# A change to a kernel

A Trainium2 kernel in raw Bass. Each change is traced through the code before it is run; then its result is given, and at the end why.

## The inputs

From the reference program:

~~~python
D_MODEL = 1024
BATCH = 1
SEQ = 2048
DEPTH = 1
DEC_BATCH = 8
DEC_SEQ = 4
PAST_LEN = 16384
PAGE_SIZE = 128
HG_WIDTH = D_MODEL // 2
HG_DK = 128
HG_DV = 128
HG_HEADS = HG_WIDTH // HG_DK
HG_CHUNK = 64
CM_WIDTH = D_MODEL - HG_WIDTH
CM_GROUPS = 4
CM_GROUP_DIM = CM_WIDTH // CM_GROUPS
CM_CHUNK = 128
IN_WIDTH = 4 * HG_WIDTH + 2 * CM_WIDTH
N_MEM = 256
X_HEADS = 4
X_HEAD_DIM = D_MODEL // X_HEADS
D_FF = 4 * D_MODEL
EPS = 1e-6
kernel_name = "hybrid_hgrn2_gmlp_memxattn_step"
_drawn_inputs = setup_inputs
def setup_inputs(seed: int = 0) -> dict:
    key = jax.random.key(seed)
    ks = jax.random.split(key, 32)
    def nrm(k, shape, scale):
        return jax.random.normal(k, shape, jnp.float32) * scale
    def gain(k, shape):
        return 1.0 + 0.02 * jax.random.normal(k, shape, jnp.float32)
    return {
        "x_prompt": nrm(ks[0], (BATCH, SEQ, D_MODEL), 1.0),
        "x_sample": nrm(ks[1], (DEC_BATCH, DEC_SEQ, D_MODEL), 1.0),
        "mem_prompt": nrm(ks[2], (BATCH, N_MEM, D_MODEL), 1.0),
        "state_hgrn": nrm(ks[3], (DEPTH, DEC_BATCH, HG_HEADS, HG_DK, HG_DV), 0.3),
        "cache_mem_k": nrm(ks[4], (DEPTH, DEC_BATCH, N_MEM, X_HEADS, X_HEAD_DIM), 1.0),
        "cache_mem_v": nrm(ks[5], (DEPTH, DEC_BATCH, N_MEM, X_HEADS, X_HEAD_DIM), 1.0),
        "lb_param": nrm(ks[6], (DEPTH + 1, HG_WIDTH), 0.5),
        "g_mix": gain(ks[7], (DEPTH, D_MODEL)),
        "w_in": nrm(ks[8], (DEPTH, D_MODEL, IN_WIDTH), D_MODEL ** -0.5),
        "hg_norm_g": gain(ks[9], (DEPTH, HG_WIDTH)),
        "ln_v_g": gain(ks[10], (DEPTH, CM_WIDTH)),
        "ln_v_b": nrm(ks[11], (DEPTH, CM_WIDTH), 0.02),
        "w_s": nrm(ks[12], (DEPTH, CM_GROUPS, CM_CHUNK, CM_CHUNK), CM_CHUNK ** -0.5),
        "b_s": gain(ks[13], (DEPTH, CM_GROUPS, CM_CHUNK)),
        "w_out": nrm(ks[14], (DEPTH, D_MODEL, D_MODEL), D_MODEL ** -0.5),
        "g_cross": gain(ks[15], (DEPTH, D_MODEL)),
        "g_mem": gain(ks[16], (DEPTH, D_MODEL)),
        "w_cq": nrm(ks[17], (DEPTH, D_MODEL, D_MODEL), D_MODEL ** -0.5),
        "w_ck": nrm(ks[18], (DEPTH, D_MODEL, D_MODEL), D_MODEL ** -0.5),
        "w_cv": nrm(ks[19], (DEPTH, D_MODEL, D_MODEL), D_MODEL ** -0.5),
        "w_co": nrm(ks[20], (DEPTH, D_MODEL, D_MODEL), D_MODEL ** -0.5),
        "g_mlp": gain(ks[21], (DEPTH, D_MODEL)),
        "w_up": nrm(ks[22], (DEPTH, D_MODEL, D_FF), D_MODEL ** -0.5),
        "w_down": nrm(ks[23], (DEPTH, D_FF, D_MODEL), D_FF ** -0.5),
        "g_final": gain(ks[24], (D_MODEL,)),
    }
def setup_inputs(seed=0):
    import zlib
    import numpy as np
    out = dict(_drawn_inputs(seed))
    spreads = {}
    factors = {'hg_norm_g': 8.0,
     'ln_v_g': 7.622,
     'ln_v_b': 7.611,
     'b_s': 6.128,
     'g_cross': 8.0,
     'g_mem': 2.848,
     'g_mlp': 3.258,
     'g_final': 8.174}
    for name, (base, spread) in spreads.items():
        noise = np.random.default_rng([zlib.crc32(name.encode()), seed]).standard_normal(out[name].shape)
        drawn = base * np.exp(spread * noise) if base else spread * noise
        out[name] = __import__('jax').numpy.asarray(drawn.astype(out[name].dtype))
    for name, factor in factors.items():
        out[name] = (out[name] * factor).astype(out[name].dtype)
    return out
~~~

## The kernel

This version passes the check below. Parts that the changes do not touch are left out, as marked.

~~~python
import concourse.bass as bass
from concourse import mybir
from contextlib import ExitStack
F32 = mybir.dt.float32
F32R = mybir.dt.float32r
ACT = mybir.ActivationFunctionType
ALU = mybir.AluOpType
AX = mybir.AxisListType
P = 128
D = 1024
KD = D // P
SEQ = 2048
BT = 512
# ... lines 14 to 18 left out
NM = 256
MT = NM // P
XD = 256
DB, DS = 8, 4
NS = DB * DS
EPS = 1e-6
RING = 8
RAW = 4
# ... lines 27 to 30 left out
ATT_SCALE = XD ** -0.5
BLOCKS = ("first", "second", "third", "last")
# ... lines 33 to 39 stand in the diff
SLV = 3
KV = 3
S_WEIGHTS = ([("zqf", "w_in", 0, 0), ("zig", "w_in", 0, D), ("zuv", "w_in", 0, 2 * D), ("wo", "w_out", 0, 0),
# ... lines 43 to 62 left out
    return sum(per[p] for p in PHASES[:PHASES.index(phase)])
class Event:
    def __init__(self, sem, mem=0, block=0, last=None, step=1, prime=0, first=None):
        self.sem, self.step, self.prime = sem, step, prime
        self.names = {"mem": mem, "first": block if first is None else first, "second": block, "third": block,
                      "last": block if last is None else last}
        self.per = {k: v if isinstance(v, int) else len(v) for k, v in self.names.items()}
    def at(self, pos, i):
        if isinstance(i, (str, tuple)):
            i = self.names[pos].index(i)
        return (i + (before(self.per, pos) + 1)) * self.step + self.prime
class Links:
    def __init__(self, sem):
        self.sem, self.n = sem, 0
    def next(self):
        self.n += 1
        return self.n
def block_jobs(last):
    jobs = [(1, "zf"), (0, "zi"), (1, "zq"), (1, "kt"), (0, "zv"), (0, "zg")]
# ... lines 82 to 92 left out
    for i, job in enumerate(mlp):
        if not last and job in (("dn", 6, 1), ("dn", 7, 1)):
            jobs += [(1, ("n1", job[1] - 6))]
# ... lines 96 to 112 stand in the diff
def weight_tiles(job):
    name = job if isinstance(job, str) else job[0]
    if name in ("zf", "zq", "zi", "zg", "zv", "zu", "wo", "sc", "co", "up", "ck", "cv"):
# ... lines 116 to 119 left out
        self.sem, self.names, self.n = sem, names, 0
# ... lines 121 to 124 left out
class Jobs:
    def __init__(self):
        self.lists = {"mem": mem_jobs(), **{b: block_jobs(b == "last") for b in BLOCKS}}
        self.of, self.counts = {}, {}
        for phase, jobs in self.lists.items():
            tiles = done = 0
# ... lines 131 to 139 left out
def program(nc, I, O):
    jobs = Jobs()
    ctx = ExitStack()
    def sb(name, shape, dt=F32, stack=ctx):
        return stack.enter_context(nc.sbuf_tensor(name, shape, dt))
    def sem(name):
        return ctx.enter_context(nc.semaphore(name))
    def event(name, mem=0, block=0, last=None, step=1, prime=0, first=None):
        return Event(sem(name), mem, block, last, step, prime, first)
    w_pairs = nc.dram_tensor("w_pairs", [W_TILES["first"] * P, 2 * 512], F32).ap()
    with ctx:
# ... lines 151 to 156 left out
        w_raw = sb("w_raw", [P, RAW, 512])
        w_ring = sb("w_ring", [P, RING, 2, 512], F32R)
        w_hi, w_lo = w_ring[:, :, 0, :], w_ring[:, :, 1, :]
        zero = sb("zero", [P, 1])
# ... lines 161 to 170 left out
        gain = sb("gain", [P, D])
# ... lines 172 to 176 left out
        rstd = sb("rstd", [P, 37])
# ... lines 178 to 183 left out
        a_hi = sb("a_hi", [P, KD, BT], F32R)
        a_lo = sb("a_lo", [P, KD, BT], F32R)
        with ExitStack() as z:
            sb("below_xs0", [P, 2 * D], F32, z)
            xs0 = sb("xs0", [NS, D], F32, z)
            xns0 = sb("xns0", [NS, D], F32, z)
# ... lines 190 to 193 left out
        with ExitStack() as z:
            stage = [sb(f"stage{i}", [P, 2, 2, 512], F32R, z) for i in range(2)]
# ... lines 196 to 220 left out
        with ExitStack() as z:
# ... lines 222 to 224 left out
            xn = sb("xn", [P, TT, D], F32, z)
            nx = [sb(f"nx{i}", [P, D], F32, z) for i in range(2)]
        with ExitStack() as z:
            sb("below_junk", [P, 6 * D], F32, z)
            junk = sb("junk", [P, 2, D], F32, z)
# ... lines 230 to 235 stand in the diff
            vt_lo = sb("vt_lo", [P, KD, NM], F32R, z)
            kn = [sb(f"kn{i}", [P, MT, 512], F32, z) for i in range(2)]
            wq = sb("wq", [P, 4, D], F32, z)
            sb("mem_nx", [P, 2, D], F32, z)
            wt_hi = [sb(f"wt_hi{i}", [P, KD, P], F32R, z) for i in range(2)]
            wt_lo = [sb(f"wt_lo{i}", [P, KD, P], F32R, z) for i in range(2)]
            mem_raw = [sb(f"mem_raw{i}", [P, 4, 512], F32, z) for i in range(2)]
            ws_raw = sb("ws_raw", [P, H, P], F32, z)
            lbp = sb("lbp", [P, 2, H], F32, z)
# ... lines 245 to 272 left out
        with ExitStack() as z:
# ... lines 274 to 287 left out
            with ExitStack() as y:
                sb("below_s_all", [P, 4 * D], F32, y)
                s_all = sb("s_all", [P, DB, NM], F32, y)
        half = [ctx.enter_context(nc.psum_tensor(f"half{i}", [P, 4, 512], F32)) for i in range(2)]
        phases = ("mem", "second", "last")
        h0, h1, tl, dn = zip(*(jobs.counts[p] for p in phases))
        mem_in, consts_in = sem("mem_in"), sem("consts_in")
# ... lines 295 to 304 stand in the diff
        w_stored = [Event(sem(f"w_stored{i}"), 0, 0, step=16, prime=16, first=raw // RING) for i in range(RING)]
        w_pair_in = [Event(sem(f"w_pair_in{i}"), 0, tl[1] // RING, step=16, first=folded // RING) for i in range(RING)]
# ... lines 307 to 320 left out
        xn_ready = event("xn_ready", [("nm", t) for t in range(MT)] + n1_rows, halves + n1_rows + y_rows,
# ... lines 322 to 352 left out
        ws_transposed, lb_args, lb_exps, setup_ready = (
            sem(n) for n in ("ws_transposed", "lb_args", "lb_exps", "setup_ready"))
        kn_out = [sem(f"kn_out{i}") for i in range(2)]
        s_out = sem("s_out")
        act_sem, dve_sem = sem("act_chain"), sem("dve_chain")
# ... lines 358 to 363 left out
        def step(name):
            steps, = (x for x in (pe_s, act_s, dve_s) if name in x.names)
            return steps.sem, steps.names.index(name) + 1
        def own_columns(m):
            return m[:, :, :, 0:DS]
        def of_request(m, k, b):
# ... lines 370 to 376 stand in the diff
        def kv_loads(kind, r):
            order = [r % 2 for r in range(DB)] + [i for g in V_GROUPS for i in range(len(g))]
            n = r + (DB if kind == "v" else 0)
            return order[n], sum(i == order[n] for i in order[:n + 1])
        def head_rows(h):
            return slice(h * NS, h * NS + NS)
# ... lines 383 to 390 left out
        def out(pos, job):
            h, use, *_ = jobs.of[pos, job]
            return evacuated[h].sem, evacuated[h].at(pos, use)
        def evacuated_of(pos, job):
            return evacuated[jobs.of[pos, job][0]].sem
        def out_of(pos, job):
            return half[jobs.of[pos, job][0]]
# ... lines 398 to 412 left out
        def ring_half(g):
            return w_ring[:, 4 * (g % 2):4 * (g % 2) + 4]
        def raw_of(g):
            return g if g < 3 else (g - 3) % 2
        def raw_tiles(g):
            return w_raw if raw_of(g) == 2 else mem_raw[raw_of(g)]
        def raw_loads(g):
            return sum(raw_of(i) == raw_of(g) for i in range(g + 1))
        def ring_half_used(g):
# ... lines 422 to 433 stand in the diff
        n_consts = 8
        @block.sync
        def _(sp):
            sp.sem_inc(y_out.sem, y_out.prime)
            for dst, src in ((x[:, 0:MT, :], I["mem_prompt"][0].rearrange("(t p) d -> p t d", p=P)),
                             (ident[:], I["c_ident"]), (gain[:], I["g_mem"][0:1, :].broadcast_to([P, D]))):
# ... lines 440 to 458 left out
            def load(pos, i0, w, row0, col0, ks=range(KD)):
                for i, k in enumerate(ks):
                    if pos != "first":
                        sp.wait_ge(w_used.sem, w_used.at(pos, i0 + i) - RING)
                        load_pair(i0 + i)
                        continue
                    s = i % RAW
                    sp.wait_ge(w_split.sem, w_split.at(pos, split_index(i0 + i)) - RAW)
                    sp.dma_start(w_raw[:, s, :], w[row0 + k * P:row0 + k * P + P, col0:col0 + 512]
                                 ).then_inc(w_in[s].sem, 16)
                    if i0 + i >= RAW and not FOLD1 <= i0 + i < FOLD1 + RAW:
                        store_pair(i0 + i - RAW)
            def load_folded(pos, i0):
                if pos == "first" and i0 == FOLD0:
# ... lines 473 to 480 stand in the diff
                        sp.wait_ge(w_stored[i % RING].sem, w_stored[i % RING].at(pos, FOLD0 // RING - 1))
                    load_pair(i)
            def load_gain(g):
                sp.dma_start(gain[:], g.broadcast_to([P, D])).then_inc(gain_in.sem, 16)
            def load_nx(t, row):
                sp.dma_start(nx[t % 2][:], I["x_prompt"][0, row + t * P:row + t * P + P, :]
                           ).then_inc(nx_in[t % 2].sem, 16)
            def load_group(g):
                if g >= 3:
                    sp.wait_ge(mem_lo.sem, mem_lo.at(pos, g - 3 if g < 5 else g - 2))
# ... lines 491 to 497 left out
                sp.dma_start(dst, w).then_inc(mem_w_in[raw_of(g)], 16)
            def load_wq(k):
                if k >= 4:
                    sp.wait_ge(*done(pos, ("wq", k - 4)))
                sp.dma_start(wq[:, k % 4, :], I["w_cq"][0][k * P:k * P + P, :]).then_inc(wq_in[k % 4].sem, 16)
# ... lines 503 to 513 left out
            sp.wait_ge(*done(pos, ("nm", MT - 1)))
# ... lines 515 to 522 left out
            for k in range(KD):
                if k < 4:
                    load_wq(k + 4)
                store_folded(("mq", k))
                if k in (2, 4):
                    load_group(5 + k // 2)
            for g in range(8, GROUPS):
                load_group(g)
                if g == 9:
# ... lines 532 to 545 stand in the diff
                        sp.wait_ge(xn_ready.sem, xn_ready.at(pos, -1))
                        load_gain(I["g_cross"][0:1, :])
                if pos == "first":
                    first_sample_loads()
                load(pos, 6 * KD, I["w_out"][0], 0, 0, (4, 5, 6, 7, 0, 1, 2, 3))
# ... lines 551 to 556 left out
                sp.wait_ge(xn_ready.sem, xn_ready.at(pos, ("n2", 1)))
# ... lines 558 to 566 left out
                sp.wait_ge(xn_ready.sem, xn_ready.at(pos, ("n3", 1)))
# ... lines 568 to 574 left out
                for t in (2, 3) if not last else ():
                    sp.wait_ge(xn_ready.sem, xn_ready.at(pos, ("n1", t - 2)))
                    load_nx(t, row + BT)
                load(pos, 27 * KD + 4, I["w_down"][0], FF - 512, 512, range(4))
                if not last:
                    sp.wait_ge(xn_ready.sem, xn_ready.at(pos, ("n1", TT - 1)))
# ... lines 581 to 655 left out
                sp.wait_ge(w_split.sem, w_split.at("first", split_index(i)))
                store_pair(i)
            for s in range(RING):
                sp.wait_ge(w_stored[s].sem, w_stored[s].at("first", raw // RING - 1))
# ... lines 660 to 663 left out
            for t in range(TT):
                sp.wait_ge(xn_ready.sem, xn_ready.at(last_block, ("y", t)))
                sp.wait_ge(y_left, t + 1)
                r = SEQ - BT + t * P
                sp.dma_start(O[0][0, r:r + P, :], xn[:, t, :]).then_inc(y_out.sem, 16)
# ... lines 669 to 671 left out
        def _(pool):
            pool.sem_inc(w_split.sem, RAW)
            nc.gpsimd.memset(zero[:], 0.0).then_inc(w_rounded, 1)
            pool.wait_ge(w_rounded, 1)
            def split(g, k, skipped):
                n, s = skipped * FOLD0, k % RAW
                pool.wait_ge(w_stored[k].sem, g * 16 + (n // RING * 16 + 16))
                pool.wait_ge(w_in[s].sem, g * (16 * RING // RAW) + (n // RAW * 16 + 16 * (k // RAW + 1)))
                pool.wait_ge(w_used.sem, g * RING + (W_TILES["mem"] + skipped * FOLD1 + k + 1))
                nc.gpsimd.tensor_tensor(w_hi[:, k, :], w_raw[:, s, :], zero[:].to_broadcast([P, 512]),
                                        ALU.add).then_inc(w_rounded, 1)
                pool.wait_ge(w_rounded, g * RING + (n + k + 2))
                nc.gpsimd.tensor_tensor(w_lo[:, k, :], w_raw[:, s, :], w_hi[:, k, :].bitcast(F32),
                                        ALU.subtract).then_inc(w_split.sem, 1)
            for s in range(RING):
                pool.sem_inc(w_stored[s].sem, 16)
            with pool.Fori(0, FOLD0 // RING) as g:
                for k in range(RING):
                    if k % 4 == 0:
                        pool.wait_ge(*done("mem", ("nv", 5 if k == 0 else 7)))
# ... lines 692 to 696 left out
        def _(pe):
            pe.sem_inc(w_used.sem, RING)
            for h in range(2):
                pe.sem_inc(evacuated[h].sem, 1)
            def begin(pos, job, needs=(), back=1):
                h, use, *_ = jobs.of[pos, job]
                last = {h: use - back}
                for j in needs:
                    hj, uj, *_ = jobs.of[pos, j]
                    last[hj] = max(last.get(hj, uj), uj)
                for hj, uj in sorted(last.items()):
                    pe.wait_ge(evacuated[hj].sem, evacuated[hj].at(pos, uj))
                return half[h]
            def gemm(pos, job, kind, hi, lo, tiles=4, needs=(), ks=range(KD), turns=None, after=None):
                tiles_in, t0 = weight_tiles(job), jobs.of[pos, job][2]
                ks = list(ks)[:tiles_in]
                turns = range(tiles_in) if turns is None else turns
# ... lines 714 to 720 stand in the diff
                    else:
                        n = t0 + i - (FOLD0 if pos == "first" else 0)
                        pe.wait_ge(w_pair_in[s].sem, w_pair_in[s].at(pos, n // RING))
                    for j in range(tiles):
                        if i == 0 and after is not None:
                            if j == 0:
                                pe.wait_ge(lo_half_ready.sem, lo_half_ready.at(pos, after))
                            if j == 2:
                                pe.wait_ge(*out(pos, after))
                        c = slice(j * P, j * P + P)
                        if kind == "T":
                            parts = ((w_lo[:, s, c], hi[:, k, :]), (w_hi[:, s, c], lo[:, k, :]),
                                     (w_hi[:, s, c], hi[:, k, :]))
                        else:
                            parts = ((lo[:, k, c], w_hi[:, s, :]), (hi[:, k, c], w_lo[:, s, :]),
                                     (hi[:, k, c], w_hi[:, s, :]))
                        for q, (l, r) in enumerate(parts):
                            m = nc.tensor.matmul(ps[:, j, :], l, r, start=(i == 0 and q == 0),
                                                 stop=(i == tiles_in - 1 and q == 2))
                    m.then_inc(w_used.sem, 1)
# ... lines 741 to 752 left out
            def rows_transposed(pos, p):
                pe.wait_ge(xn_ready.sem, xn_ready.at(pos, ("n1", 2 * p + 1)))
                transposes(pos, ("n1", p), [xn[:, t, k * P:k * P + P] for t in (2 * p, 2 * p + 1) for k in range(KD)])
            def half_transposed(pos, tag, c):
                pe.wait_ge(xn_ready.sem, xn_ready.at(pos, (tag, c)))
                transposes(pos, (tag, c), [xg[c][:, t, k * P:k * P + P] for k in range(4) for t in range(TT)])
            def to_columns(name, ps, tiles):
                for i, t in enumerate(tiles):
                    m = nc.tensor.transpose(ps[:, i * NS:i * NS + NS], t, ident[0:NS, 0:NS])
                m.then_inc(pe_s.did(name), 1)
# ... lines 763 to 784 stand in the diff
                                  i == 2 * h, i == 2 * h + 1)
                m.then_inc(pe_done.sem, 1)
# ... lines 787 to 793 stand in the diff
                    for i in range(2):
                        v = slice(mt * P, mt * P + P)
# ... lines 796 to 826 stand in the diff
                ps = levels_of(pos, u)
# ... lines 828 to 871 left out
            def block_products(pos, last):
# ... lines 873 to 882 left out
                keys_to_rows(begin(pos, "kt"), 0).then_inc(pe_done.sem, 1)
# ... lines 884 to 1081 left out
                    to_columns("n2", ps[:, 1, :], tiles_of(xns))
# ... lines 1083 to 1127 left out
                    to_columns("n3", ps[:, 1, :], tiles_of(xns))
# ... lines 1129 to 1143 left out
        def _(act):
# ... lines 1145 to 1150 left out
            def rsqrt(pos, tag, n):
# ... lines 1152 to 1156 left out
                nc.scalar.activation(y0[:, c], lnv[:, c], ACT.Exp, scale=-0.5).then_inc(rstd0_ready.sem, 1)
            def squares(tag, tiles, junk):
                for i, t in enumerate(tiles):
                    ins = nc.scalar.activation(junk[i], t, ACT.Square, accum_out=ss[:, stat(tag) + i:stat(tag) + i + 1])
                ins.then_inc(ssq_ready.sem, 1)
# ... lines 1162 to 1168 left out
            def round_hi(pos, job, dst, src, scale=1.0):
                act.wait_ge(*done(pos, job))
                nc.scalar.activation(dst, src, ACT.Copy, scale=scale).then_inc(hi_ready.sem, 1)
# ... lines 1172 to 1176 left out
            def n1_squares(pos, p):
                t = 2 * p
                tables("natural_log_exp_and_others")
                act.wait_ge(nx_in[0].sem, nx_in[0].at(pos, p))
                squares("n1" + "ab"[p], [nx[0][:]], [xn[:, t, :]])
                rsqrt(pos, "n1" + "ab"[p], 2)
# ... lines 1183 to 1187 left out
            def split_hi(g):
                act.wait_ge(mem_w_in[raw_of(g)], 16 * raw_loads(g))
                if g >= 2:
                    act.wait_ge(*ring_half_used(g))
                nc.scalar.copy(ring_half(g)[:, :, 0, :], raw_tiles(g)[:]).then_inc(mem_hi.sem, 1)
            def rows_out(name, c):
# ... lines 1194 to 1200 stand in the diff
            def features_hi(name, c, dst):
                round_hi(pos, (name, c), dst[:, 4 * c:4 * c + 4, :], feature_tiles(out_of(pos, (name, c)), NM))
            def staged_hi(job, scale=1.0):
                tile, stored, n = staged(job)
# ... lines 1205 to 1224 stand in the diff
                else:
                    staged_hi(("mq", k), ATT_SCALE)
                if (name, k) in (("mq", 1), ("mq", 3)):
                    split_hi(4 + k // 2)
            split_hi(6)
            n1_squares(pos, 0)
# ... lines 1231 to 1245 stand in the diff
                act.wait_ge(out_done, 32)
            def sample_scalar(pos, e):
                ps = half[other_half(pos, e)]
# ... lines 1249 to 1255 left out
                if (pos, e) == ("first", 2):
# ... lines 1257 to 1265 left out
                    nc.scalar.activation(dec_s[:], dec_s[:], ACT.Exp, scale=-1.0).then_inc(act_s.did("decays"), 1)
# ... lines 1267 to 1270 left out
                    nc.scalar.copy(kd_s[:], ps[:, 2, 0:P]).then_inc(act_s.did("kd_rows"), 1)
# ... lines 1272 to 1279 left out
                if (pos, e) == ("first", 4):
                    act.wait_ge(*step("o"))
                    nc.scalar.copy(o_s[:], ps[:, 0, 0:P]).then_inc(act_s.did("o_rows"), 1)
# ... lines 1283 to 1289 left out
                if pos == "second" and 3 <= e <= 6:
                    for i in range(2):
                        r = 2 * (e - 3) + i
                        act.wait_ge(*step(f"kt{r}"))
                        nc.scalar.copy(kts[i][:, 0:4, :], keys_part(ps, 0)).then_inc(act_s.did(f"kts{r}_0"), 1)
# ... lines 1295 to 1307 left out
                if (pos, e) == ("third", 1):
                    act.wait_ge(*step("pv0"))
                    nc.scalar.copy(ca[:], ps[:, 0, 0:XD]).then_inc(act_s.did("ca0"), 1)
# ... lines 1311 to 1316 left out
            def block_scalar(pos, b, last):
                def decays(u):
# ... lines 1319 to 1325 left out
                    nc.scalar.activation(lvl[u % 2][:], lvl[u % 2][:], ACT.Exp).then_inc(decays_ready.sem, 1)
                def rows_of(ps, b):
                    return ps[:, b // 2, (b % 2) * 2 * P:(b % 2) * 2 * P + 2 * P].rearrange("p (j c) -> p j c", c=P)
                def unit_out(u):
# ... lines 1330 to 1336 left out
                    nc.scalar.copy(added[u % 2][:], rows_of(ps, 2))
                    nc.scalar.copy(vv[:, c, 2 * p * P:2 * p * P + 2 * P], ps[:, 0, 0:2 * P]
                                   ).then_inc(evacuated_of(pos, ("out", u)), 1)
                    act.wait_ge(*out(pos, ("out", u)))
                    for j in range(2):
                        i = 2 * p + j
                        ins = nc.scalar.activation(osq[:, j, :], vv[:, c, i * P:i * P + P], ACT.Square,
# ... lines 1344 to 1351 stand in the diff
                nc.scalar.activation(by_head(bn[:, 1]), zf, ACT.Sigmoid).then_inc(evacuated_of(pos, "zf"), 1)
                tables("natural_log_exp_and_others")
                act.wait_ge(*out(pos, "zf"))
                for h in range(H):
                    ins = nc.scalar.activation(bn[:, 1, :, h, :], bn[:, 1, :, h, :], ACT.Ln, scale=oml[:, h:h + 1],
# ... lines 1357 to 1359 left out
                nc.scalar.copy(vv[:], out_of(pos, "zi")[:]).then_inc(evacuated_of(pos, "zi"), 1)
# ... lines 1361 to 1367 left out
                nc.scalar.copy(kdt[:], rows_of(out_of(pos, "kt"), 3)).then_inc(evacuated_of(pos, "kt"), 1)
                for u in range(UNITS):
                    if u + 2 < UNITS and u != SWAP:
                        decays(u + 2)
                    for at, name, dst in ((0, "zv", vn), (SWAP, "zg", gate), (6, "zu", uu)):
                        if u == at:
                            tables("sigmoid_and_others" if name == "zg" else "gelu_apprx_tanh_and_others")
                            act.wait_ge(*done(pos, name))
                            nc.scalar.activation(dst[:], out_of(pos, name)[:], ACT.Sigmoid if name == "zg" else
                                                 ACT.Gelu_apprx_tanh).then_inc(evacuated_of(pos, name), 1)
# ... lines 1378 to 1397 left out
                def exps(g, t):
                    act.wait_ge(max_ready.sem, max_ready.at(pos, g * TT + t))
                    ps = out_of(pos, ("sc", g))
                    for j in range(2):
                        h = 2 * g + j
                        ins = nc.scalar.activation(pp[:, t, h * NM:h * NM + NM], ps[:, t, j * NM:j * NM + NM], ACT.Exp,
                                                   scale=rstd[:, stat("n2") + t:stat("n2") + t + 1],
                                                   bias=mx[:, t, h:h + 1], accum_out=psums[:, t, h:h + 1])
                    ins.then_inc(evacuated_of(pos, ("sc", g)) if t == TT - 1 else exp_ready.sem, 1)
# ... lines 1407 to 1414 left out
                def relu_square(e):
# ... lines 1416 to 1418 left out
                    nc.scalar.activation(relu[:], out_of(pos, ("up", e))[:], ACT.Relu).then_inc(relu_ready.sem, 1)
# ... lines 1420 to 1456 left out
                for t in range(TT):
                    act.wait_ge(xn_ready.sem, xn_ready.at(pos, ("y", t)))
                    act.dma_start(O[0][0, b * BT + t * P:b * BT + t * P + P, :], xn[:, t, :]).then_inc(y_out.sem, 16)
# ... lines 1460 to 1462 left out
        def _(dve):
# ... lines 1464 to 1481 left out
            def rest_lo(pos, job, dst, hi, src, scale=None):
                dve.wait_ge(hi_ready.sem, hi_ready.at(pos, job))
                if scale is None:
                    ins = nc.vector.tensor_tensor(dst, src, hi.bitcast(F32), ALU.subtract)
                else:
                    ins = nc.vector.scalar_tensor_tensor(dst, src, scale, hi.bitcast(F32), ALU.mult, ALU.subtract)
                ins.then_inc(evacuated_of(pos, job), 1)
            def rest_lo_halves(pos, job, dst, hi):
                for a, ready in ((0, hi_half_ready), (2, hi_ready)):
                    dve.wait_ge(ready.sem, ready.at(pos, job))
                    nc.vector.tensor_tensor(dst[:, a:a + 2, :], out_of(pos, job)[:, a:a + 2, :],
                                            hi[:, a:a + 2, :].bitcast(F32), ALU.subtract
                                            ).then_inc(lo_half_ready.sem if a == 0 else evacuated_of(pos, job), 1)
            def mean_squares(pos, tag, n, tiles, junk):
                for i, t in enumerate(tiles):
                    c = stat(tag) + n - len(tiles) + i
                    ins = nc.vector.tensor_tensor_reduce(out=junk[i], in0=t, in1=t, scale=1.0, scalar=0.0,
                                                         op0=ALU.mult, op1=ALU.add, accum_out=ss[:, c:c + 1])
                ins.then_inc(dve_sem, 1)
                dve.wait_ge(dve_sem, link.next())
                dve.wait_ge(ssq_ready.sem, ssq_ready.at(pos, tag))
                newton(pos, tag, n, 1.0 / D)
            def scaled_row(tag, i, dst, src):
# ... lines 1505 to 1518 stand in the diff
            pos = "mem"
            dve.wait_ge(mem_in, 48)
# ... lines 1521 to 1541 left out
            def columns(job, name, ps, n=KD, dst=xt):
                dve.wait_ge(*step(job))
                nc.vector.tensor_copy(dst[:, 0:n, :], ps[:, 0:n * NS].rearrange(
                    "p (k s) -> p k s", s=NS)).then_inc(dve_s.did(name), 1)
            stats_s = (ss_s, var_s, y0_s, yt_s, rstd_s)
            def split_lo(g):
# ... lines 1548 to 1567 stand in the diff
                rows = slice(g * GROUP, g * GROUP + GROUP)
                for i in (slice(0, 3), slice(4, 7, 2)):
                    nc.vector.tensor_copy(masks[rows, i, 0:GROUP], masks[rows, i, rows])
            nc.vector.tensor_tensor(masks[:, 3], masks[:, 7], masks[:, 5], ALU.subtract)
            nc.vector.tensor_tensor(lbm[:], lbp[:, 0, :], lbp[:, 1, :], ALU.max).then_inc(dve_sem, 1)
            dve.wait_ge(dve_sem, link.next())
            for r in range(2):
                ins = nc.vector.tensor_tensor(lbp[:, r, :], lbp[:, r, :], lbm[:], ALU.subtract)
            ins.then_inc(lb_args, 1)
            for g in range(2, 4):
                split_lo(g)
# ... lines 1579 to 1586 stand in the diff
            nc.vector.reciprocal(lbm[:], lbm[:]).then_inc(lb_exps, 1)
            dve.wait_ge(lb_exps, 3)
# ... lines 1589 to 1619 stand in the diff
                return t.rearrange("p h (b t) -> p (h b) t", t=DS)
            def quadrant(ps, c, p):
# ... lines 1622 to 1656 left out
            def sample_vector(pos, e):
# ... lines 1658 to 1665 left out
                if (pos, e) == ("first", 2):
# ... lines 1667 to 1677 left out
                    nc.vector.tensor_tensor(requests(dec_s[:, SLV]), lf[:, :, DS - 1:DS].to_broadcast(
                        [P, H * DB, DS]), lf, ALU.subtract).then_inc(dve_s.did("args"), 1)
# ... lines 1680 to 2011 left out
                    nc.vector.tensor_tensor(relu[:], relu[:], out_of(pos, ("up", e))[:], ALU.mult
                                            ).then_inc(sq_ready.sem, 1)
# ... lines 2014 to 2101 left out
    arrays, I = {}, {}
# ... lines 2103 to 2105 left out
        I[name] = nc.dram_tensor(f"in_{name}", a.shape, _mybir.dt.from_np(a.dtype), kind="ExternalInput").ap()
# ... lines 2107 to 2110 left out
~~~

## The check

Each version is built for the chip and then run in the instruction-level simulator with its race detector on. The run must end, and the outputs must be finite and agree with the reference within bounds. A version can fail by a data race, a semaphore race, a deadlock, NaN or inf, wrong values, a read of memory that it has not written, or a refusal by the build. The simulator fills memory that was never written with NaN and refuses most reads of bytes that still belong to an earlier tile. The race detector takes semaphore waits and drains, with what follows from them, as order. Queue order serves between TensorE's matmuls and transposes, except in the row-tile case below; on another engine it does not order a compute instruction's write after an earlier compute instruction's read, whatever the distance. It also counts as data races, when nothing orders them, two engines on one PSUM bank and 32-partition quadrant, reads included; two matmuls from different row tiles of one tiling mode into one bank and quadrant; and two Pool instructions in which different Q7 cores both read or both write the same 16 partitions, the cores being counted from each operand's start partition. A wait on an engine's compute instruction covers its earlier compute instructions. Most reads of SBUF or PSUM bytes last written under another tensor's name are refused, padding included.

## Change 1, to the kernel above

~~~diff
--- before.py
+++ after.py
@@ -33,7 +33,9 @@
 W_TILES = {"mem": 4 * KD, **{b: 28 * KD for b in BLOCKS}}
 FOLD0, FOLD1 = 8 * KD, 12 * KD
 GROUPS = 12
-ROWS_AT = {3: 1, 6: 0}
+ROWS_AT = {4: 1, 6: 0}
+STORES = (6, 6, 2, 2)
+WARM = 20
 SWAP = 4
 FILL = (5, 3, 2, 3, 2, 4, 3, 2)
 SG = NS + DS
@@ -96,17 +98,19 @@
         jobs += [(i % 2, job)]
     return jobs
 def fold_order():
-    jobs = [("wq", 0)]
+    jobs = []
     for k in range(KD):
         jobs += ([("wq", k + 1)] if k + 1 < KD else []) + [("mq", k)]
     return jobs
 def mem_jobs():
-    jobs = [(c, (name, c)) for name in ("nm", "ck", "ckt") for c in range(2)]
+    jobs = [(c, ("nm", c)) for c in range(2)] + [(0, ("ck", 0)), (0, ("wq", 0)), (1, ("ck", 1))]
+    jobs += [(c, ("ckt", c)) for c in range(2)]
     jobs += [(0 if name == "wq" else 1, (name, k)) for name, k in fold_order()]
-    jobs += [(c, (name, c)) for name in ("cv", "cvt") for c in range(2)]
+    jobs += [(0, ("cv", 0)), (1, ("cv", 1)), (0, ("cvt", 0))]
     for j in range(KD):
         jobs += [(1, ("n1", ROWS_AT[j]))] if j in ROWS_AT else []
         jobs += [(0, ("nv", j))]
+        jobs += [(1, ("cvt", 1))] if j == 1 else []
     return jobs
 def split_index(i):
     return i if i < FOLD0 else i - (FOLD1 - FOLD0)
@@ -230,6 +234,8 @@
             sb("below_xg", [P, 2 * D], F32, z)
             xg = [sb(f"xg{i}", [P, TT, 512], F32, z) for i in range(2)]
         with ExitStack() as z:
+            with ExitStack() as y:
+                stage += [sb(f"stage{i}", [P, 2, 2, 512], F32R, y) for i in (2, 3)]
             kt_hi = sb("kt_hi", [P, KD, NM], F32R, z)
             kt_lo = sb("kt_lo", [P, KD, NM], F32R, z)
             vt_hi = sb("vt_hi", [P, KD, NM], F32R, z)
@@ -295,10 +301,11 @@
         folded = FOLD1 - FOLD0
         raw = tl[1] - folded
         mem_w_in = [sem(f"mem_w_in{i}") for i in range(3)]
+        nm_rstd, ring_quarter_hi, ring_quarter = sem("nm_rstd"), sem("ring_quarter_hi"), sem("ring_quarter")
         mem_hi = event("mem_hi", GROUPS)
         mem_lo = event("mem_lo", GROUPS)
         wq_in = [event(f"wq_in{i}", 2, step=16) for i in range(4)]
-        m_stored = [event(f"m_stored{i}", KD, step=16) for i in range(2)]
+        m_stored = [event(f"m_stored{i}", n, step=16) for i, n in enumerate(STORES)]
         w_in = [Event(sem(f"w_in{i}"), 0, 0, step=16, first=raw // RAW) for i in range(RAW)]
         w_rounded = sem("w_rounded")
         w_split = event("w_split", 0, 0, prime=RAW, first=raw)
@@ -370,7 +377,7 @@
             return m[:, k].rearrange("p b s -> p (b s)")[:, b * NS:b * NS + NS]
         last_block = "last"
         def stat(tag):
-            return {"nm": 28, "n1a": 28, "n1b": 30, "y": 32, "ya": 32, "yb": 34, "ln": 16, "oa": 0, "ob": 12, "n2": 20, "n3": 24}[tag]
+            return {"nm": 32, "n1a": 28, "n1b": 30, "y": 32, "ya": 32, "yb": 34, "ln": 16, "oa": 0, "ob": 12, "n2": 20, "n3": 24}[tag]
         SQ = slice(0, NS)
         def keys_part(ps, part):
             return ps[:, 2 * part:2 * part + 2, :].rearrange("p a (i m) -> p (a i) m", m=NM)
@@ -422,12 +429,17 @@
             if g >= GROUPS - 2:
                 return done("mem", ("nv", 1 if g == GROUPS - 2 else 3))
             return w_used.sem, w_used.at("mem", 4 * g - 5)
+        def first_bank(job):
+            name, k = job
+            return 2 * ((k + 1) % 2) if name == "mq" or job == ("wq", 0) else 2 * (k % 2)
         def folded_banks(pos, job):
-            b0 = 2 * (job[1] % 2)
+            b0 = first_bank(job)
             return out_of(pos, job)[:, b0:b0 + 2, :]
         def staged(job):
-            n = job[1] // 2 + (KD // 2 if job[0] == "nv" else 0)
-            return stage[job[1] % 2], m_stored[job[1] % 2], n
+            name, k = job
+            if name == "mq":
+                return stage[k % 2], m_stored[k % 2], k // 2
+            return stage[k % 4], m_stored[k % 4], k // 4 + (KD // 2 if k % 4 < 2 else 0)
         def feature_tiles(ps, width=P):
             return ps[:, 0:2, :].rearrange("p a (k c) -> p (a k) c", c=width)
         block = ctx.enter_context(nc.Block())
@@ -473,8 +485,8 @@
                     for i in range(FOLD0 - RAW, FOLD0):
                         sp.wait_ge(w_split.sem, w_split.at(pos, i))
                         store_pair(i)
-                    for m in m_stored:
-                        sp.wait_ge(m.sem, m.at("mem", KD - 1))
+                    for m, n in zip(m_stored, STORES):
+                        sp.wait_ge(m.sem, m.at("mem", n - 1))
                 for i in range(i0, i0 + KD):
                     sp.wait_ge(w_used.sem, w_used.at(pos, i) - RING)
                     if pos == "first" and i0 == FOLD0:
@@ -532,14 +544,16 @@
                     for t in (2, 3):
                         sp.wait_ge(xn_ready.sem, xn_ready.at(pos, ("n1", t - 2)))
                         load_nx(t, 0)
-            load("first", 0, I["w_in"][0], 0, 512, range(4))
+                    load("first", 0, I["w_in"][0], 0, 512, range(4))
             for j in range(KD):
                 store_folded(("nv", j))
+                if j in (5, 6):
+                    load("first", j - 1, I["w_in"][0], 0, 512, range(j - 1, j))
             def block_loads(pos, row, last):
                 w_in_ = I["w_in"][0]
                 for i, c in enumerate((512, 1024, 0, 2560, 1536, 2048)):
                     if i == 0 and pos == "first":
-                        load(pos, 4, w_in_, 0, c, range(4, 8))
+                        load(pos, 6, w_in_, 0, c, range(6, 8))
                     else:
                         load(pos, i * KD, w_in_, 0, c)
                     if i == 2:
@@ -714,7 +728,9 @@
                 ps = begin(pos, job, needs) if turns[0] == 0 and after is None else out_of(pos, job)
                 for i in turns:
                     k, s = ks[i], (t0 + i) % RING
-                    if pos == "mem":
+                    if pos == "mem" and (job, i) in ((("ck", 0), 0), (("ck", 0), 1)):
+                        pe.wait_ge(ring_quarter, 1)
+                    elif pos == "mem":
                         pe.wait_ge(mem_lo.sem, mem_lo.at(pos, (t0 + i) // 4))
                     elif pos == "first" and not FOLD0 <= t0 < FOLD1:
                         pe.wait_ge(w_split.sem, w_split.at(pos, split_index(t0 + i)))
@@ -763,22 +779,26 @@
             def tiles_of(t, n=KD):
                 return [t[:, k * P:k * P + P] for k in range(n)]
             pos = "mem"
+            pe.wait_ge(w_rounded, 1)
+            for i in range(WARM):
+                nc.tensor.matmul(half[1][:, 3, 0:P], zero[:].to_broadcast([P, P]), zero[:].to_broadcast([P, P]),
+                                 start=True, stop=True)
             pe.wait_ge(mem_in, 48)
             for t in range(MT):
                 pe.wait_ge(xn_ready.sem, xn_ready.at(pos, ("nm", t)))
                 transposes(pos, ("nm", t), [xn[:, t, k * P:k * P + P] for k in range(KD)])
-            for c in range(2):
-                gemm(pos, ("ck", c), "M", a_hi, a_lo, MT, needs=[("nm", MT - 1)])
             def rows_to_features(job, needs):
                 transposes(pos, job, [kn[job[1]][:, t, j * P:j * P + P] for j in range(4) for t in range(MT)], needs)
             def query_weight(k):
                 pe.wait_ge(wq_in[k % 4].sem, wq_in[k % 4].at(pos, k // 4))
                 transposes(pos, ("wq", k), [wq[:, k % 4, i * P:i * P + P] for i in range(KD)],
-                           back=1 if k == 0 else 2, bank0=2 * (k % 2))
+                           back=2, bank0=first_bank(("wq", k)))
             def key_product(k):
-                begin(pos, ("mq", k), needs=[("wq", k)], back=1 if k == 0 else 2)
+                begin(pos, ("mq", k), needs=[("wq", k)], back=2)
                 ps = folded_banks(pos, ("mq", k))
                 for h in range(H):
+                    if k == 0 and h % 2 == 0:
+                        pe.wait_ge(*out(pos, ("ckt", h // 2)))
                     for i in (2 * h, 2 * h + 1):
                         m = three(ps[:, h // 2, (h % 2) * NM:(h % 2) * NM + NM],
                                   (wt_hi[k % 2][:, i, :], wt_lo[k % 2][:, i, :]), (kt_hi[:, i, :], kt_lo[:, i, :]),
@@ -787,7 +807,7 @@
             def value_product(j):
                 h, mt = divmod(j, 2)
                 pe.wait_ge(mem_lo.sem, mem_lo.at(pos, 8 + h))
-                begin(pos, ("nv", j), needs=[("cvt", 1)], back=1 if j == 0 else 2)
+                begin(pos, ("nv", j), needs=[("cvt", j // 4)], back=1 if j == 0 else 2)
                 ps = folded_banks(pos, ("nv", j))
                 w = ring_half(8 + h)
                 for c in range(2):
@@ -796,31 +816,35 @@
                         m = three(ps[:, c, :], (vt_hi[:, 2 * h + i, v], vt_lo[:, 2 * h + i, v]),
                                   (w[:, 2 * i + c, 0, :], w[:, 2 * i + c, 1, :]), i == 0, i == 1)
                 m.then_inc(pe_done.sem, 1)
+            gemm(pos, ("ck", 0), "M", a_hi, a_lo, MT, needs=[("nm", MT - 1)])
+            query_weight(0)
+            gemm(pos, ("ck", 1), "M", a_hi, a_lo, MT)
+            pe.wait_ge(*step("xn1"))
+            to_columns("n1", half[1][:, 3, :], tiles_of(xns0))
             for c in range(2):
                 rows_to_features(("ckt", c), [("ck", c)])
             for name, k in fold_order():
                 if name == "wq":
                     query_weight(k)
-                    if k == 1:
-                        pe.wait_ge(*step("xn1"))
-                        to_columns("n1", half[1][:, 3, :], tiles_of(xns0))
                 else:
-                    if k == 1:
+                    if k == 0:
                         pe.wait_ge(*step("xt1"))
                     key_product(k)
-            for c in range(2):
-                gemm(pos, ("cv", c), "M", a_hi, a_lo, MT)
+            gemm(pos, ("cv", 0), "M", a_hi, a_lo, MT)
+            gemm(pos, ("cv", 1), "M", a_hi, a_lo, MT, turns=range(4))
+            rows_to_features(("cvt", 0), [("cv", 0)])
+            gemm(pos, ("cv", 1), "M", a_hi, a_lo, MT, turns=range(4, 8))
             pe.wait_ge(consts_in, 16 * n_consts)
             for g in range(H):
                 m = nc.tensor.transpose(half[1][:, 3, g * P:g * P + P], ws_raw[:, g, :], ident[:])
             m.then_inc(ws_transposed, 1)
-            for c in range(2):
-                rows_to_features(("cvt", c), [("cv", c)])
-            pe.wait_ge(setup_ready, 1)
             for j in range(KD):
                 if j in ROWS_AT:
+                    pe.wait_ge(setup_ready, 1)
                     rows_transposed(pos, ROWS_AT[j])
                 value_product(j)
+                if j == 1:
+                    rows_to_features(("cvt", 1), [("cv", 1)])
             def within_chunk(pos, u):
                 c, p = divmod(u, 2)
                 pe.wait_ge(scaled_ready.sem, scaled_ready.at(pos, u))
@@ -1194,7 +1218,11 @@
                 act.wait_ge(*done(pos, (name, c)))
                 if name == "cv":
                     act.wait_ge(kn_out[c], 16)
-                nc.scalar.copy(kn[c][:], out_of(pos, (name, c))[:, 0:MT, :]).then_inc(evacuated_of(pos, (name, c)), 1)
+                act.wait_ge(nm_rstd, 1)
+                for t in range(MT):
+                    ins = nc.scalar.activation(kn[c][:, t, :], out_of(pos, (name, c))[:, t, :], ACT.Copy,
+                                               scale=rstd[:, stat("nm") + t:stat("nm") + t + 1])
+                ins.then_inc(evacuated_of(pos, (name, c)), 1)
                 act.wait_ge(*out(pos, (name, c)))
                 act.dma_start(O[4 if name == "ck" else 5][0, 0].rearrange("(t p) h d -> p t (h d)", p=P)[
                     :, :, c * 512:c * 512 + 512], kn[c][:]).then_inc(kn_out[c], 16)
@@ -1205,20 +1233,25 @@
                 if n:
                     act.wait_ge(stored.sem, stored.at(pos, n - 1))
                 round_hi(pos, job, tile[:, :, 0, :], folded_banks(pos, job), scale)
-            squares("nm", [x[:, 0, :]], [xn[:, 0, :]])
+            squares("nm", [x[:, 0, :]], [junk[:, 0, :]])
+            for t, signal in ((0, ring_quarter_hi), (1, mem_hi.sem)):
+                round_hi(pos, ("nm", t), a_hi[:, :, t * P:t * P + P], feature_tiles(out_of(pos, ("nm", t))))
+                if t == 0:
+                    act.wait_ge(mem_w_in[raw_of(0)], 16 * raw_loads(0))
+                tiles = slice(2 * t, 2 * t + 2)
+                nc.scalar.copy(ring_half(0)[:, tiles, 0, :], raw_tiles(0)[:, tiles, :]).then_inc(signal, 1)
+            split_hi(1)
             rsqrt(pos, "nm", MT)
-            split_hi(0)
-            for t in range(MT):
-                round_hi(pos, ("nm", t), a_hi[:, :, t * P:t * P + P], feature_tiles(out_of(pos, ("nm", t))))
-            for g in range(1, 4):
+            for g in range(2, 4):
                 split_hi(g)
+            act.wait_ge(lb_args, 1)
+            nc.scalar.activation(lbp[:], lbp[:], ACT.Exp).then_inc(lb_exps, 1)
             rsqrt_s("n1", 1, var, lnv, y0)
-            for c in range(2):
-                rows_out("ck", c)
+            rows_out("ck", 0)
+            round_hi(pos, ("wq", 0), wt_hi[0][:], feature_tiles(folded_banks(pos, ("wq", 0))))
+            rows_out("ck", 1)
             for c in range(2):
                 features_hi("ckt", c, kt_hi)
-            act.wait_ge(lb_args, 1)
-            nc.scalar.activation(lbp[:], lbp[:], ACT.Exp).then_inc(lb_exps, 1)
             for name, k in fold_order():
                 if name == "wq":
                     round_hi(pos, ("wq", k), wt_hi[k % 2][:], feature_tiles(folded_banks(pos, ("wq", k))))
@@ -1231,15 +1264,16 @@
             split_hi(7)
             rows_out("cv", 0)
             split_hi(8)
+            features_hi("cvt", 0, vt_hi)
+            n1_squares(pos, 1)
+            split_hi(9)
             rows_out("cv", 1)
-            for c in range(2):
-                features_hi("cvt", c, vt_hi)
-            split_hi(9)
-            n1_squares(pos, 1)
             for j in range(KD):
                 if j in ROWS_AT:
                     n1_hi(pos, ROWS_AT[j])
                 staged_hi(("nv", j))
+                if j == 1:
+                    features_hi("cvt", 1, vt_hi)
                 if j in (1, 3):
                     split_hi(10 + j // 2)
             for out_done in kn_out:
@@ -1344,8 +1378,8 @@
                                                    accum_out=ss[:, 4 * c + i:4 * c + i + 1])
                     ins.then_inc(o_ready.sem, 1)
                 tables("sigmoid_and_others")
-                for m in m_stored if pos == "first" else ():
-                    act.wait_ge(m.sem, m.at("mem", KD - 1))
+                for m, n in zip(m_stored, STORES) if pos == "first" else ():
+                    act.wait_ge(m.sem, m.at("mem", n - 1))
                 act.wait_ge(*done(pos, "zf"))
                 zf = out_of(pos, "zf")[:].rearrange("p h (c t) -> p h c t", c=TT)
                 nc.scalar.activation(by_head(kq[:, 0]), zf, ACT.Sigmoid, scale=-1.0)
@@ -1505,14 +1539,18 @@
                 c = stat(tag) + i
                 nc.vector.scalar_tensor_tensor(dst, src, rstd[:, c:c + 1], gain[:], ALU.mult, ALU.mult
                                                ).then_inc(xn_ready.sem, 1)
-            def n1_rows_scaled(pos, p):
+            def n1_statistics(pos, p):
                 t = 2 * p
                 if p == 0:
                     dve.wait_ge(gain_in.sem, gain_in.at(pos, "n1"))
                 dve.wait_ge(nx_in[1].sem, nx_in[1].at(pos, p))
                 mean_squares(pos, "n1" + "ab"[p], 2, [nx[1][:]], [xn[:, t + 1, :]])
+            def n1_row_scaled(p, i):
+                scaled_row("n1" + "ab"[p], i, xn[:, 2 * p + i, :], nx[i][:])
+            def n1_rows_scaled(pos, p):
+                n1_statistics(pos, p)
                 for i in range(2):
-                    scaled_row("n1" + "ab"[p], i, xn[:, t + i, :], nx[i][:])
+                    n1_row_scaled(p, i)
             def n1_lo(pos, p):
                 dst, src = pair(pos, p, a_lo)
                 rest_lo(pos, ("n1", p), dst, pair(pos, p, a_hi)[0], src)
@@ -1548,20 +1586,29 @@
                 dve.wait_ge(mem_hi.sem, mem_hi.at(pos, g))
                 nc.vector.tensor_tensor(ring_half(g)[:, :, 1, :], raw_tiles(g)[:], ring_half(g)[:, :, 0, :].bitcast(F32),
                                         ALU.subtract).then_inc(mem_lo.sem, 1)
+            def split_lo_part(g, a, signal):
+                if (g, a) == (0, 0):
+                    dve.wait_ge(ring_quarter_hi, 1)
+                else:
+                    dve.wait_ge(mem_hi.sem, mem_hi.at(pos, g))
+                c = slice(2 * a, 2 * a + 2)
+                nc.vector.tensor_tensor(ring_half(g)[:, c, 1, :], raw_tiles(g)[:, c, :],
+                                        ring_half(g)[:, c, 0, :].bitcast(F32), ALU.subtract).then_inc(signal, 1)
             def features_lo(name, c, hi, lo):
                 s = slice(4 * c, 4 * c + 4)
                 rest_lo(pos, (name, c), lo[:, s, :], hi[:, s, :], feature_tiles(out_of(pos, (name, c)), NM))
             def staged_lo(job, scale=None):
                 tile, _, _ = staged(job)
                 rest_lo(pos, job, tile[:, :, 1, :], tile[:, :, 0, :], folded_banks(pos, job), scale)
-            mean_squares(pos, "nm", MT, [x[:, 1, :]], [xn[:, 1, :]])
             for t in range(MT):
-                scaled_row("nm", t, xn[:, t, :], x[:, t, :])
-            split_lo(0)
+                nc.vector.tensor_tensor(xn[:, t, :], x[:, t, :], gain[:], ALU.mult).then_inc(xn_ready.sem, 1)
             for t in range(MT):
                 rest_lo(pos, ("nm", t), a_lo[:, :, t * P:t * P + P], a_hi[:, :, t * P:t * P + P],
                         feature_tiles(out_of(pos, ("nm", t))))
+                split_lo_part(0, t, ring_quarter if t == 0 else mem_lo.sem)
             split_lo(1)
+            mean_squares(pos, "nm", MT, [x[:, 1, :]], [junk[:, 1, :]])
+            dve.sem_inc(nm_rstd, 1)
             dve.wait_ge(consts_in, 16 * n_consts)
             nc.vector.memset(state[:], 0.0)
             for g in range(1, P // GROUP):
@@ -1579,8 +1626,6 @@
             dve.wait_ge(xs0_in, 16)
             dve.wait_ge(gain_in.sem, gain_in.at(pos, "n1"))
             norm_s("n1", "xn1", xs0[:], xns0[:], gain[SQ, :], (ss, var, y0, yt, rstd))
-            for c in range(2):
-                features_lo("ckt", c, kt_hi, kt_lo)
             dve.wait_ge(lb_exps, 1)
             nc.vector.tensor_tensor(lbm[:], lbp[:, 0, :], lbp[:, 1, :], ALU.add).then_inc(lb_exps, 1)
             dve.wait_ge(lb_exps, 2)
@@ -1589,31 +1634,41 @@
             nc.vector.tensor_tensor(lb[:], lbp[:, 0, :], lbm[:], ALU.mult).then_inc(lb_exps, 1)
             dve.wait_ge(lb_exps, 4)
             nc.vector.tensor_scalar(oml[:], lb[:], -1.0, 1.0, ALU.mult, ALU.add).then_inc(lb_exps, 1)
+            def query_weight_lo(k):
+                rest_lo(pos, ("wq", k), wt_lo[k % 2][:], wt_hi[k % 2][:], feature_tiles(folded_banks(pos, ("wq", k))))
+            query_weight_lo(0)
+            columns("n1", "xt1", half[1][:, 3, :])
+            for c in range(2):
+                features_lo("ckt", c, kt_hi, kt_lo)
             for name, k in fold_order():
                 if name == "wq":
-                    rest_lo(pos, ("wq", k), wt_lo[k % 2][:], wt_hi[k % 2][:],
-                            feature_tiles(folded_banks(pos, ("wq", k))))
-                    if k == 1:
-                        columns("n1", "xt1", half[1][:, 3, :])
+                    query_weight_lo(k)
                 else:
                     staged_lo(("mq", k), ATT_SCALE)
-                if (name, k) in (("mq", 1), ("mq", 3)):
-                    split_lo(4 + k // 2)
+                    if k in (1, 3):
+                        split_lo_part(4 + k // 2, 0, dve_sem)
+                        link.next()
+                    if k in (2, 4):
+                        split_lo_part(3 + k // 2, 1, mem_lo.sem)
             split_lo(6)
             n1_rows_scaled(pos, 0)
             split_lo(7)
             split_lo(8)
+            features_lo("cvt", 0, vt_hi, vt_lo)
+            n1_statistics(pos, 1)
             dve.wait_ge(ws_transposed, 1)
             nc.vector.tensor_tensor(ws_t[:], half[1][:, 3, :].rearrange("p (g c) -> p g c", c=P),
                                     masks[:, 7:8, :].to_broadcast([P, H, P]), ALU.mult).then_inc(setup_ready, 1)
-            for c in range(2):
-                features_lo("cvt", c, vt_hi, vt_lo)
+            n1_row_scaled(1, 0)
             split_lo(9)
-            n1_rows_scaled(pos, 1)
             for j in range(KD):
                 if j in ROWS_AT:
                     n1_lo(pos, ROWS_AT[j])
                 staged_lo(("nv", j))
+                if j == 0:
+                    n1_row_scaled(1, 1)
+                if j == 1:
+                    features_lo("cvt", 1, vt_hi, vt_lo)
                 if j in (1, 3):
                     split_lo(10 + j // 2)
             def requests(t):
~~~

### Trace

1. The diff in order.
 - Constants: `ROWS_AT` {4: 1, 6: 0}, `STORES`, `WARM`.
 - `fold_order` and `mem_jobs` reordered (half and use numbers).
 - `stage2`, `stage3`, placed under `kt_hi`/`kt_lo`.
 - New semaphores `nm_rstd`, `ring_quarter_hi`, `ring_quarter`; `m_stored` split over four stages.
 - `stat("nm")` moves to 32.
 - `first_bank`, `staged`: PSUM banks and stage slots.
 - SP: the `m_stored` waits; the first `load` moves under `g == 9`; tiles 4 and 5 load inside the `nv` loop; `block_loads` starts at tile 6.
 - PE: warm matmuls into `half[1]` bank 3, quarter waits, reordered products.
 - ACT: rows scaled by `rstd` on the way out, reordered rounding.
 - DVE: unscaled `xn`, partial splits, late statistics in `junk`.

2. Warm matmuls. Is `zero` written first? Pool's memset increments `w_rounded` and PE has `pe.wait_ge(w_rounded, 1)`. The output in `half[1]` bank 3 precedes the `nm` transposes on the same TensorE queue, which orders them. Closed.

3. Stages. `stage2` is 2·2·512·4 = 8 KiB, the size of `kt_hi`; `stage3` lies over `kt_lo`. Is `kt_hi` still read when `nv` 2 is rounded into it? ACT waits for `done(nv 2)`, and PE issues that after `mq` 7, the last reader of `kt_hi`. Uses: stage 0 takes mq 0, 2, 4, 6 and nv 0, 4, six in all; stage 2 takes nv 2, 6. `STORES` = (6, 6, 2, 2) agrees, and `n` for nv 4 is 1 + 4 = 5, whose wait is on store 4. Both halves of the tile are rewritten under the stage name. Closed for the printed users.

4. Quarter split. ACT copies ring tiles 0:2 and signals `ring_quarter_hi`; DVE's part (0, 0) waits for 1 and signals `ring_quarter`; PE uses that for turns 0 and 1 of `("ck", 0)`, slots 0 and 1. Turns 2 and 3 wait on `mem_lo.at(0)`, signalled after part 1. Groups 4 and 5: k = 1 gives part (4, 0), k = 2 gives 3 + 1 = 4, k = 3 gives 5, k = 4 gives 5. The extra `dve_sem` increments are counted by `link.next()`. Closed.

5. `nm_rstd`. The Trainium skill's PSUM page says an increment by a sequencer instruction does not show completion of earlier engine work. Could `dve.sem_inc(nm_rstd, 1)` pass newton's last write? The body of `newton` is left out. The old version read `rstd` as a scalar operand in `scaled_row` directly after `mean_squares`, with no wait of its own there, which needs a wait inside newton; `sem_inc` stands behind the same point. Column 32 is not reused until `y`, so the late `cv` rows still find it.

6. `junk` for `nm`. It begins 24 KiB above the common base and is 8 KiB; `vt_lo` follows 8 + 8 + 8 KiB and occupies the same bytes. DVE writes `vt_lo` after waiting on ACT's `hi_ready`, so ACT's earlier junk write is covered, and `vt_lo` is filled under its own name before PE reads it.

7. PSUM reorder. `nv` 0 takes `half[0]` banks 0 and 1 with back=1, after `cvt` 0 is evacuated; `nv` 1 takes banks 2 and 3, last held by `wq` 7. `ws` transposes use `half[1]` bank 3, whose last holder `mq` 6 was evacuated before `cv` 1 began, since that waits for `mq` 7. `cvt` 0 finishes ahead of `cv` 1 although listed after it; ACT visits `cvt` 0 first, and the two are counted on separate semaphores. `rows_transposed` now waits for `setup_ready`. No conflict.

8. First-block loads. The function, unchanged, reads:
 `for i, k in enumerate(ks):` … `s = i % RAW` … `sp.dma_start(w_raw[:, s, :], …).then_inc(w_in[s].sem, 16)`.
 The slot comes from the local index, not from `i0 + i`. Is every new `i0` a multiple of RAW = 4?
 - `load("first", 0, …, range(4))`: tiles 0..3 in slots 0..3.
 - j = 5: `load("first", 4, …, range(4, 5))`: tile 4, i = 0, slot 0. Agrees with 4 % 4.
 - j = 6: `load("first", 5, …, range(5, 6))`: tile 5, i = 0, slot 0. Pool expects slot 5 % 4 = 1.
 - `load(pos, 6, w_in_, 0, c, range(6, 8))`: tile 6 in slot 0, tile 7 in slot 1; Pool expects 2 and 3.
 The old call `load(pos, 4, …, range(4, 8))` put 4..7 in slots 0..3.

9. What orders tile 5's DMA into slot 0? Its wait is `w_split.at("first", split_index(5)) - RAW`, which means tile 1 has been split. Tile 4's raw data sits in slot 0, and Pool reads it only in `split` with k = 4, after `done("mem", ("nv", 7))`. Nothing makes SP wait for tile 4's split, nor for tile 4's DMA through `w_in[0]`. `store_pair(0)` and `store_folded(("nv", 6))` concern other data by name (their bodies are left out), and tile 4's split cannot precede nv 7. The DMA page says two DMAs on one queue are not ordered in their writes and need the completion semaphore. So tile 5's write to `w_raw[:, 0, :]` is unordered with tile 4's write and with both Pool reads of tile 4. Tile 6, waiting only for tile 2's split, adds a third write.

10. The semaphores also go wrong. Pool's tile 4 wants `w_in[0]` at 32, which tiles 4, 5 and 6 can all raise. Tile 5 wants `w_in[1]` at 32, supplied by tile 7's load. Tile 6 wants `w_in[2]` at 32, but only tile 2 has raised it. The next load into slot 2 is tile 10, which waits for tile 6's split. Pool and SP then wait on each other, so a run that survived would stop there.

11. Weighing. Steps 2 to 7 give no fault in the printed lines. The slot index in `load` is certain to be wrong for tiles 5, 6 and 7. The earliest consequence is the unordered overwrite of raw slot 0 during the `nv` loop; the shared count and the deadlock at tile 6 come later. The forecast is a data race on `w_raw[:, 0, :]`, with a hang as the next most likely report.

Verdict before the run: it fails with a data race (chance of passing: 3 in 100).

### Result

The version failed with a data race.

~~~text
RaceCondition: Single-core race (core 0)
WRITE(w_raw) without proper synchronization with prior op WRITE(w_raw) that updates w_in0 to 32, but this WRITE only waited on w_in0 >= 16. Both are SDMA packets (numbered per (queue, engine) ring, over the whole run, in the order their producers registered them): prior is packets on HWDGE queue of SP (qSPDynamicHW) engines 0,1,2,3,4,5,6,7,8,9,10,11,12,13,14,15 (#55 on engine 0); current is packets on HWDGE queue of SP (qSPDynamicHW) engines 0,1,2,3,4,5,6,7,8,9,10,11,12,13,14,15 (#58 on engine 0): same ring (engine 0), but no packet from #55 up to (not including) #58 carries DMB or WB, and a b [cut]
Prior Instruction I-143 :  SP DMACopy wait:S[w_split]>=5 out=[dt.float32@w_raw_set:[[2048, 128], [1, 512]]] in=[dt.float32@in_w_in_set+1573376:[[3072, 128], [1, 512]]] queue=qSPDynamicHW mode=Copy oob_is_err=True cce_op=AluOpType.bypass single_packet=False ant_dge_precooked=True  update:S[w_in0]+=16
Current Instruction I-148 :  SP DMACopy wait:S[w_split]>=6 out=[dt.float32@w_raw_set:[[2048, 128], [1, 512]]] in=[dt.float32@in_w_in_set+1966592:[[3072, 128], [1, 512]]] queue=qSPDynamicHW mode=Copy oob_is_err=True cce_op=AluOpType.bypass single_packet=False ant_dge_precooked=True  update:S[w_in0]+=16
~~~

## Trying a fix

Steps 8 and 9 found this: `I-143` (`w_split` >= 5) is tile 4 and `I-148` (`w_split` >= 6) is tile 5, both writing raw slot 0 and raising `w_in0`. The repair must supply the tile's own slot, which also mends tiles 6 and 7.

~~~diff
--- before.py
+++ after.py
@@ -475,5 +475,5 @@
                         load_pair(i0 + i)
                         continue
-                    s = i % RAW
+                    s = (i0 + i) % RAW
                     sp.wait_ge(w_split.sem, w_split.at(pos, split_index(i0 + i)) - RAW)
                     sp.dma_start(w_raw[:, s, :], w[row0 + k * P:row0 + k * P + P, col0:col0 + 512]
~~~

Tiles 4 to 7 now land in slots 0 to 3, each after the split of the tile four earlier, and each `w_in` semaphore gets the count that Pool expects. The other printed `load` calls start at multiples of 4, so their slots do not move. The remaining risk is a fault that the early stop hid: the stages over `kt_hi` and `kt_lo` against first-block tensors in left-out lines, or the late `nm` statistics. A pass is more likely than not. Chance of passing: 75 in 100.

The patched version passed the check.

The run confirms that the absolute index removes the reported race, and the check found no other fault behind it; the patched version was not run on a chip. The patch cures the fault: tiles 5, 6 and 7 reach the slots that Pool reads. It adds no wait and gives up neither an overlap nor a part of the change. Calls starting only at multiples of 4 would also agree, but would take back the split loads.

## Why change 1 failed

The deciding rule is in the Trainium skill's DMA page: one queue alone does not order two DMAs in their writes; on SP's queue, as here, the second must be issued after a wait that follows from the first one's completion, directly or through another engine.

Before the change the starts were multiples of 4 (`load(pos, 4, …, range(4, 8))`), so the local and absolute slots agreed and the existing split wait covered each reuse.

A chip would be harmed: the writes are unordered and tile 4's raw data is exposed.

The trace in hindsight. Steps 8 and 9 decided it, and they hold: the local slot index, then the write onto a slot still in use.

Step 10's hang recounts from the printed lines. The failing run stopped before it, so it was not run; the patched version, with the absolute slot, does not have it.

Step 5 rested on the unprinted body of `newton`, step 7 on the unprinted `done` counts, and step 9 set aside the unprinted bodies of `store_pair` and `store_folded`. The message settles the last. The passing run raises no objection to the places in steps 2 to 7.

To carry over. When a change splits a load sequence into calls with new starting tiles, check whether the ring slot inside the helper comes from the local or the absolute index, and compare it with the slot that the consumer and the reuse wait assume.
